# A change to a kernel

A Trainium2 kernel in Tile for eight cores. Each change is traced through the code before it is run; then its result is given, and at the end why.

## The inputs

From the reference program:

~~~python
D_MODEL = 1024
BATCH = 1
SEQ = 1024
DEPTH = 1
EPS = 1e-6
A_HEAD_DIM = 64
A_HEADS_PER_GROUP = 4
A_GROUPS = ((128, 1), (512, 4), (2048, 16))
A_HEADS = A_HEADS_PER_GROUP * len(A_GROUPS)
A_WIDTH = A_HEADS * A_HEAD_DIM
A_OUT = A_HEADS_PER_GROUP * A_HEAD_DIM
A_ROT_DIM = A_HEAD_DIM // 4
A_ROPE_THETA = 500000.0
B_HEADS = 8
B_NOPE = 64
B_ROPE = 32
B_QK = B_NOPE + B_ROPE
B_V = 64
B_Q_RANK = 512
B_KV_RANK = 256
B_ROPE_THETA = 10000.0
B_BLOCK = 128
B_OUT = B_HEADS * B_V
D_FF = 4 * D_MODEL
IN_A = 3 * A_WIDTH
IN_B = B_Q_RANK + B_KV_RANK + B_ROPE
IN_G = 2 * D_MODEL
IN_TOTAL = IN_A + IN_B + IN_G
kernel_name = "hybrid_dilated_swa_mla_block"
_drawn_inputs = setup_float32
def setup_float32(seed: int = 0) -> dict:
    key = jax.random.key(0)
    ks = jax.random.split(key, 18)
    f = jnp.float32
    def w(k, shape):
        return jax.random.normal(k, shape, f) * (shape[0] ** -0.5)
    def gain(k, n):
        return 1.0 + 0.05 * jax.random.normal(k, (n,), f)
    return {
        "x": jax.random.normal(ks[0], (BATCH, SEQ, D_MODEL), f),
        "norm_mix_pre": gain(ks[1], D_MODEL),
        "w_in": w(ks[2], (D_MODEL, IN_TOTAL)),
        "b_gate": 0.02 * jax.random.normal(ks[3], (IN_G,), f),
        "mla_q_norm": gain(ks[4], B_Q_RANK),
        "mla_w_uq": w(ks[5], (B_Q_RANK, B_HEADS * B_QK)),
        "mla_kv_norm": gain(ks[6], B_KV_RANK),
        "mla_w_ukv": w(ks[7], (B_KV_RANK, B_HEADS * (B_NOPE + B_V))),
        "w_o_a": w(ks[8], (A_OUT, D_MODEL)),
        "w_o_b": w(ks[9], (B_OUT, D_MODEL)),
        "w_out": w(ks[10], (D_MODEL, D_MODEL)),
        "norm_mix_post": gain(ks[11], D_MODEL),
        "norm_mlp_pre": gain(ks[12], D_MODEL),
        "w_ff1": w(ks[13], (D_MODEL, D_FF)),
        "w_ff2": w(ks[14], (D_FF, D_MODEL)),
        "norm_mlp_post": gain(ks[15], D_MODEL),
    }
def setup_float32(seed=0):
    import zlib
    import numpy as np
    out = dict(_drawn_inputs(seed))
    spreads = {}
    factors = {'b_gate': 8.0}
    for name, (base, spread) in spreads.items():
        noise = np.random.default_rng([zlib.crc32(name.encode()), seed]).standard_normal(out[name].shape)
        drawn = base * np.exp(spread * noise) if base else spread * noise
        out[name] = __import__('jax').numpy.asarray(drawn.astype(out[name].dtype))
    for name, factor in factors.items():
        out[name] = (out[name] * factor).astype(out[name].dtype)
    return out
def setup_inputs():
    return {k: jnp.asarray(v).astype(jnp.bfloat16) for k, v in setup_float32(0).items()}
~~~

## The kernel

This version passes the check below.

~~~python
import ml_dtypes
import numpy as np
from contextlib import ExitStack
import concourse.bass as bass
import concourse.tile as tile
from concourse import mybir
from concourse.kernels.custom_comms.operand import DstId, remote_transfer
from concourse.libnrt import PhysicalAddress, get_dma_mask_from_physical, logical_to_physical_core_id
from concourse.masks import make_identity
F32 = mybir.dt.float32
BF16 = mybir.dt.bfloat16
ACT = mybir.ActivationFunctionType
ALU = mybir.AluOpType
AX = mybir.AxisListType
P = 128
NC = 8
EPS = 1e-6
ALL = ("core_a", "core_b", "hbm")
NEG = -1.0e30
GROUPS = [list(range(NC))]
WIN = (0, 24, 56, 80)
QS = [min(max(16 * b - 8, 0), 96) for b in range(8)]
def input_shard_spec() -> dict[str, tuple]:
    return {
        "mla_w_uq": (None, ALL),
        "mla_w_ukv": (None, ALL),
        "w_ff1": (None, "hbm"),
        "w_ff2": ("hbm", None),
    }
def _tables():
    tok = np.arange(1024, dtype=np.float64)
    fa = 500000.0 ** (-(np.arange(8) * 2.0 / 16))
    fb = 10000.0 ** (-(np.arange(16) * 2.0 / 32))
    aa = (tok[:, None].astype(np.float32) * fa.astype(np.float32)[None]).astype(np.float64)
    ab = (tok[:, None].astype(np.float32) * fb.astype(np.float32)[None]).astype(np.float64)
    cs = np.concatenate(
        [np.cos(aa), np.sin(aa), 0.125 * np.cos(aa), 0.125 * np.sin(aa), np.cos(ab), np.sin(ab)], axis=1
    )
    cs = cs.reshape(128, 8, 64).transpose(1, 0, 2).astype(np.float32)
    order = (np.arange(128)[None, :] * 8 + np.arange(8)[:, None]).reshape(-1)
    sc = 96.0 ** -0.5
    ct = np.cos(ab[order]).T * sc
    st = np.sin(ab[order]).T * sc
    qt = np.concatenate([ct, ct, st, st], axis=0)
    masks = np.zeros((8, 128, 1408), np.float32)
    i = np.arange(128)
    r = np.arange(8)
    for c in range(8):
        t = 8 * i + c
        m0 = np.full((128, 8, 48), NEG)
        for j in range(4):
            ks = 8 * (WIN[j] + np.arange(48))[None, :] + r[:, None]
            tq = t[32 * j : 32 * j + 32]
            m0[32 * j : 32 * j + 32] = np.where(np.abs(tq[:, None, None] - ks[None]) <= 64, 0.0, NEG)
        masks[c, :, 0:384] = m0.reshape(128, 384)
        sub = 2 * i + c // 4
        k1 = 2 * i[:, None] + np.array([c // 4, 1 - c // 4])[None, :]
        masks[c, :, 384:640] = np.where(np.abs(sub[:, None, None] - k1.T[None]) <= 64, 0.0, NEG).reshape(128, 256)
        same = np.where((i[:, None] % 2) == (i[None, :] % 2), 0.0, NEG)
        masks[c, :, 640:768] = same
        for b in range(8):
            k0 = 8 * (16 * b + i % 16) + i // 16
            masks[c, :, 768 + 32 * b : 800 + 32 * b] = np.where(np.abs(k0[:, None] - t[None, QS[b] : QS[b] + 32]) <= 64, 0.0, NEG)
        masks[c, :, 1024:1280] = np.where(np.abs(k1[:, :, None] - sub[None, None, :]) <= 64, 0.0, NEG).reshape(128, 256)
        masks[c, :, 1280:1408] = same
    return cs, qt.astype(ml_dtypes.bfloat16), masks.astype(ml_dtypes.bfloat16)
def kernel(tc: tile.TileContext, ins: dict, outs: list) -> None:
    nc = tc.nc
    cs_np, qt_np, mk_np = _tables()
    cs_d = nc.inline_tensor(cs_np, name="rope_rows")
    qt_d = nc.inline_tensor(qt_np, name="rope_cols")
    mk_d = nc.inline_tensor(mk_np, name="band_masks")
    with ExitStack() as es:
        const = es.enter_context(tc.sbuf_pool(name="const", bufs=1))
        wp = es.enter_context(tc.sbuf_pool(name="wp", bufs=7))
        mm = es.enter_context(tc.psum_pool(name="mm", bufs=4))
        big = es.enter_context(tc.psum_pool(name="big", bufs=2))
        at = const
        def mm_tile(shape, dt=F32):
            return mm.tile(shape, dt, name="mm", tag="mm")
        def big_tile():
            return big.tile([P, 1024], F32, name="big", tag="big")
        def bc(ap, shape):
            return ap.to_broadcast(shape)
        warm = const.tile([P, 1], F32, name="warm")
        nc.vector.memset(warm[:], 0.0)
        nc.scalar.activation(warm[:], warm[:], ACT.Exp)
        es.enter_context(tc.manual_schedule(engines={mybir.EngineType.PE, mybir.EngineType.SP}))
        g_pre = const.tile([P, 8], BF16, name="g_pre")
        nc.scalar.dma_start(out=g_pre[:], in_=ins["norm_mix_pre"][:].rearrange("(p k) -> p k", k=8))
        SYNC = mybir.DependencyInfo(mybir.DependencyClass.Sync, mybir.DependencyReason.DATA)
        NOSYNC = mybir.DependencyInfo(mybir.DependencyClass.NoSync, mybir.DependencyReason.DATA)
        queue = []
        def wload(out, in_, after=None):
            d = nc.sync.dma_start(out=out, in_=in_)
            if len(queue) >= 3:
                tc.add_manual_dep(d.ins, queue[-3].ins.name, SYNC, reason="keep few weight loads in flight")
            if after is not None:
                tc.add_manual_dep(d.ins, after.ins.name, SYNC, reason="let the exchange go first")
            queue.append(d)
        win = ins["w_in"][:].rearrange("(p k) n -> p k n", k=8)
        def load_w(cols, src=win, after=None):
            t = wp.tile([P, 8, 512], BF16, name="w", tag="w")
            o = 0
            for a, b in cols:
                kk = 4 if b - a == 512 else 8
                for k in range(0, 8, kk):
                    wload(t[:, k : k + kk, o : o + b - a], src[:, k : k + kk, a:b], after)
                o += b - a
            return t
        def load_rows(src, lo, nk):
            t = wp.tile([P, 4, 1024], BF16, name="w", tag="w")
            for k in range(0, nk, 2):
                wload(t[:, k : k + 2, :], src.rearrange("(k p) n -> p k n", p=P)[:, lo + k : lo + k + 2, :])
            return t
        w_qc = wp.tile([P, 8, 512], BF16, name="w", tag="w")
        wload(w_qc[:, 0:2, :], win[:, 0:2, 2304:2816])
        pid = nc.sync.partition_id()
        x_sb = const.tile([P, 1024], BF16, name="x_sb")
        nc.sync.dma_start(out=x_sb[:], in_=ins["x"][0].rearrange("(i c) d -> i c d", c=NC)[:, bass.ds(pid, 1), :].squeeze(1))
        wload(w_qc[:, 2:5, :], win[:, 2:5, 2304:2816])
        wload(w_qc[:, 5:8, :], win[:, 5:8, 2304:2816])
        cs = const.tile([P, 64], F32, name="cs")
        nc.sync.dma_start(out=cs[:], in_=cs_d[bass.ds(pid, 1), :, :].squeeze(0))
        w_kv = load_w([(2816, 3104)])
        w_k = load_w([(768, 1280)])
        uq = const.tile([P, 4, 128], BF16, name="uq")
        ukv = const.tile([P, 2, 128], BF16, name="ukv")
        gq = const.tile([P, 4], BF16, name="gq")
        gkv = const.tile([P, 2], BF16, name="gkv")
        qtab = const.tile([P, 1024], BF16, name="qtab")
        with nc.allow_non_contiguous_dma(reason="small gains"):
            nc.sync.dma_start(out=uq[:, :, 0:96], in_=ins["mla_w_uq"][:].rearrange("(k p) n -> p k n", p=P))
            nc.sync.dma_start(out=ukv[:], in_=ins["mla_w_ukv"][:].rearrange("(k p) n -> p k n", p=P))
            nc.sync.dma_start(out=gq[:], in_=ins["mla_q_norm"][:].rearrange("(k p) -> p k", p=P))
            nc.sync.dma_start(out=gkv[:], in_=ins["mla_kv_norm"][:].rearrange("(k p) -> p k", p=P))
        nc.sync.dma_start(out=qtab[64:128, :], in_=qt_d[:, :])
        ident = const.tile([P, P], BF16, name="ident")
        make_identity(nc, ident[:])
        send_c = at.tile([P, 2, P], BF16, name="send_c")
        send_pe = at.tile([P, P], BF16, name="send_pe")
        send_q = at.tile([P, 4, P], BF16, name="send_q")
        send_k = at.tile([64, 8, P], BF16, name="send_k")
        send_v = [at.tile([P, 256], BF16, name=f"send_v{g}") for g in range(2)]
        kT = at.tile([97, 1024], BF16, name="kT")
        nc.vector.memset(kT[96:97, :], 1.0)
        k2a = at.tile([64, 4, P], BF16, name="k2a")
        v2 = at.tile([P, 4, P], BF16, name="v2")
        nc.vector.memset(v2[:, :, 64:128], 1.0)
        v1a = at.tile([P, 2, 4, P], BF16, name="v1a")
        nc.vector.memset(v1a[:, :, :, 64:128], 1.0)
        ones = const.tile([P, P], BF16, name="ones")
        nc.vector.memset(ones[:], 1.0)
        vb = at.tile([P, 8, 65], BF16, name="vb")
        nc.vector.memset(vb[:, :, 64:65], 1.0)
        pairs = const.tile([P, P], F32, name="pairs")
        for a in range(2):
            nc.vector.tensor_copy(pairs[:, 64 * a : 64 * a + 64], ident[:, 0:64])
            pairs_op = nc.vector.tensor_tensor(pairs[:, 64 * a : 64 * a + 64], pairs[:, 64 * a : 64 * a + 64], ident[:, 64:128], ALU.add)
        mhalf = const.tile([P, 1], F32, name="mhalf")
        nc.vector.memset(mhalf[:], -0.5)
        mone = const.tile([P, 1], F32, name="mone")
        nc.vector.memset(mone[:], -1.0)
        junk = const.tile([P, 1024], BF16, name="junk")
        def mean_sq(src, n, name, acc=None, scale=None, after=None):
            s = acc if acc is not None else const.tile([P, 1], F32, name=name)[:]
            w = src.shape[-1]
            op = nc.scalar.activation(junk[:, 0:w], src, ACT.Square, scale=n**-0.5 if scale is None else scale, accum_out=s)
            if after is not None:
                tc.add_manual_dep(op.ins, after.ins.name, NOSYNC, reason="the chunks first")
            return s
        def rpow(ms, name, eps):
            r = const.tile([P, 1], F32, name=name)
            t = const.tile([P, 1], F32, name=name + "_t")
            nc.gpsimd.tensor_scalar(t[:], ms, eps, None, ALU.add)
            nc.gpsimd.tensor_tensor(r[:], t[:], mhalf[:], ALU.pow)
            return r
        zeros = const.tile([P, 512], BF16, name="zeros")
        nc.gpsimd.memset(zeros[:], 0.0)
        def spin(n):
            pw = mm_tile([P, 512])
            for _ in range(n):
                nc.tensor.matmul(pw[:], lhsT=zeros[:, 0:P], rhs=zeros[:], start=True, stop=True)
        xr = const.tile([P, 8, P], BF16, name="xr")
        xT = const.tile([P, 8, P], BF16, name="xT")
        xs = const.tile([P, 1024], BF16, name="xs")
        def x_T(dst, src, b):
            pT = mm_tile([P, 4, P], BF16)
            for k in range(4):
                nc.tensor.transpose(pT[:, k, :], src[:, 4 * b + k :: 8], ident[:])
            return nc.vector.tensor_tensor(dst[:, 4 * b : 4 * b + 4, :], pT[:], bc(g_pre[:, 4 * b : 4 * b + 4].unsqueeze(2), [P, 4, P]), ALU.mult)
        spin(5)
        x_T(xr, x_sb, 0)
        xr_done = x_T(xr, x_sb, 1)
        msx = const.tile([P, 1], F32, name="msx")
        nc.gpsimd.tensor_scalar(msx[:], mean_sq(x_sb[:], 1024.0, "ssq_x"), EPS, None, ALU.add)
        rx = const.tile([P, 1], F32, name="rx")
        nc.gpsimd.tensor_tensor(rx[:], msx[:], mhalf[:], ALU.pow)
        eps_x = const.tile([P, 1], F32, name="eps_x")
        nc.gpsimd.tensor_scalar(eps_x[:], msx[:], EPS, None, ALU.mult)
        nc.gpsimd.tensor_scalar(cs[:, 32:64], cs[:, 32:64], rx[:], None, ALU.mult)
        xs_op = nc.vector.tensor_scalar(xs[:], x_sb[:], rx[:], None, ALU.mult)
        tc.add_manual_dep(xs_op.ins, xr_done.ins.name, NOSYNC, reason="the latents' chunks first")
        fillers = []
        def fill(n):
            while n > 0 and fillers:
                try:
                    next(fillers[0])
                    n -= 1
                except StopIteration:
                    fillers.pop(0)
        def finish(g):
            while g in fillers:
                fill(1)
        def queue_fill(g):
            fillers.append(g)
            return g
        def proj_steps(w, n, done):
            ps = mm_tile([P, 512])
            for k in range(8):
                nc.tensor.matmul(ps[:, 0:n], lhsT=xT[:, k, :], rhs=w[:, k, 0:n], start=(k == 0), stop=(k == 7))
                if k == 7:
                    done(ps)
                yield
        def proj(w, n):
            got = []
            for _ in proj_steps(w, n, got.append):
                pass
            return got[0]
        rt1 = at.tile([P, 128], F32, name="rt1")
        rt2 = at.tile([P, 128], F32, name="rt2")
        def rope(dst, src, heads, half, c_off, s_off):
            x4 = src.rearrange("p h (two f) -> p h two f", two=2)
            cc = bc(cs[:, c_off : c_off + half].unsqueeze(1).unsqueeze(1), [P, heads, 2, half])
            ss = bc(cs[:, s_off : s_off + half].unsqueeze(1).unsqueeze(1), [P, heads, 2, half])
            n = heads * 2 * half
            t1 = rt1[:, 0:n].rearrange("p (h two f) -> p h two f", two=2, f=half)
            t2 = rt2[:, 0:n].rearrange("p (h two f) -> p h two f", two=2, f=half)
            nc.vector.tensor_tensor(t1, x4, cc, ALU.mult)
            nc.vector.tensor_tensor(t2, x4, ss, ALU.mult)
            nc.vector.tensor_tensor(dst[:, :, 0:half], t1[:, :, 0, :], t2[:, :, 1, :], ALU.subtract)
            nc.vector.tensor_tensor(dst[:, :, half : 2 * half], t1[:, :, 1, :], t2[:, :, 0, :], ALU.add)
        ps = mm_tile([P, 512])
        for k in range(8):
            nc.tensor.matmul(ps[:], lhsT=xr[:, k, :], rhs=w_qc[:, k, :], start=(k == 0), stop=(k == 7))
            if k == 1:
                spin(2)
            if k in (4, 7):
                x_T(xT, xs, k // 5)
        rq = rpow(mean_sq(ps[:], 512.0, "ssq_q"), "rq", eps_x[:])
        qc = at.tile([P, 512], BF16, name="qc")
        nc.vector.tensor_scalar(qc[:], ps[:], rq[:], None, ALU.mult)
        ps = mm_tile([P, 512])
        for k in range(8):
            nc.tensor.matmul(ps[:, 0:288], lhsT=xr[:, k, :], rhs=w_kv[:, k, 0:288], start=(k == 0), stop=(k == 7))
        rkv = rpow(mean_sq(ps[:, 0:256], 256.0, "ssq_kv"), "rkv", eps_x[:])
        kvc = at.tile([P, 288], BF16, name="kvc")
        rope(kvc[:, 256:288].unsqueeze(1), ps[:, 256:288].unsqueeze(1), 1, 16, 32, 48)
        kv_op = nc.vector.tensor_scalar(kvc[:, 0:256], ps[:, 0:256], rkv[:], None, ALU.mult)
        kps = []
        ksteps = proj_steps(w_k, 512, kps.append)
        pT = mm_tile([P, 8, P], BF16)
        for k in range(4):
            nc.tensor.transpose(pT[:, k, :], qc[:, 128 * k : 128 * k + 128], ident[:])
        q_op = nc.vector.tensor_copy(send_q[:], pT[:, 0:4, :])
        tc.add_manual_dep(kv_op.ins, q_op.ins.name, NOSYNC, reason="the queries' latents first")
        for _ in range(4):
            next(ksteps)
        pK = mm_tile([P, 8, P], BF16)
        for k in range(2):
            nc.tensor.transpose(pK[:, k, :], kvc[:, 128 * k : 128 * k + 128], ident[:])
        nc.tensor.transpose(pK[64:96, 2, :], kvc[:, 256:288], ident[:])
        nc.vector.tensor_copy(send_c[:], pK[:, 0:2, :])
        ready = nc.vector.tensor_copy(send_pe[64:96, :], pK[64:96, 2, :])
        w_v = load_w([(1536, 2048)], after=ready)
        w_q0 = load_w([(0, 512)])
        w_2 = load_w([(512, 768), (1280, 1536)])
        masks = const.tile([P, 1408], BF16, name="masks")
        nc.sync.dma_start(out=masks[:], in_=mk_d[bass.ds(pid, 1), :, :].squeeze(0))
        w_v2 = load_w([(2048, 2304)])
        brow = const.tile([16, P], BF16, name="brow")
        nc.sync.dma_start(out=brow[:], in_=ins["b_gate"][:].rearrange("(n p) -> n p", p=P))
        w_g = [load_w([(3104 + 512 * j, 3616 + 512 * j)]) for j in range(4)]
        w_oa = load_rows(ins["w_o_a"][:], 0, 2)
        w_ob = load_rows(ins["w_o_b"][:], 0, 4)
        g_mp = const.tile([P, 1024], BF16, name="g_mp")
        nc.sync.dma_start(out=g_mp[:], in_=ins["norm_mix_post"][:].partition_broadcast(P))
        g_fp = const.tile([P, 512], BF16, name="g_fp")
        for hf in range(2):
            nc.sync.dma_start(out=g_fp[64 * hf : 64 * hf + 64, :], in_=ins["norm_mlp_post"][512 * hf : 512 * hf + 512].partition_broadcast(64))
        g_fpre = const.tile([P, 8], BF16, name="g_fpre")
        with nc.allow_non_contiguous_dma(reason="small gains"):
            nc.sync.dma_start(out=g_fpre[:], in_=ins["norm_mlp_pre"][:].rearrange("(k p) -> p k", p=P))
        w_out = [load_rows(ins["w_out"][:], 4 * j, 4) for j in range(2)]
        wf1 = ins["w_ff1"][:].rearrange("(k p) n -> p k n", p=P)
        w_f1 = [load_w([(512 * j, 512 * j + 512)], src=wf1) for j in range(4)]
        w_f2 = [load_rows(ins["w_ff2"][:], 4 * j, 4) for j in range(4)]
        def qk_rows(ps, lo, n, scale, name, coff):
            h = n // 64
            t = at.tile([P, n], BF16, name=name)
            nc.scalar.activation(t[:], ps[:, lo : lo + n], ACT.Copy, scale=scale)
            rope(t[:].rearrange("p (h e) -> p h e", e=64)[:, :, 0:16], ps[:, lo : lo + n].rearrange("p (h e) -> p h e", e=64)[:, :, 0:16], h, 8, coff, coff + 8)
            return t
        def heads_T(dst, s):
            pT = mm_tile([P, 8, P], BF16)
            n = s.shape[-1] // P
            for k in range(n):
                nc.tensor.transpose(pT[:, k, :], s[:, P * k : P * k + P], ident[:])
            nc.vector.tensor_copy(dst[0:64, 0 : 2 * n : 2, :], pT[0:64, 0:n, :])
            nc.vector.tensor_copy(dst[0:64, 1 : 2 * n : 2, :], pT[64:128, 0:n, :])
        def gather(dst, src, sem):
            inc = cc.remote_dma_broadcast_einops(dst[:].rearrange("p r s t -> p r (s t)"), src[:].rearrange("p s t -> p (s t)"), remote_sem=sem, repeat="R p f -> S p R f")
            cc.wait_inc(sem, inc, acquire=[dst[:]])
            return cc.triggers[-1]
        qa = at.tile([64, 12, P], BF16, name="qa")
        rows = {}
        def fill_q0(ps):
            rows["q0"] = qk_rows(ps, 0, 512, 0.125, "q01", 16)
        def fill_2(ps):
            rows["q2"] = qk_rows(ps, 0, 256, 0.125, "q2", 16)
            rows["k2"] = qk_rows(ps, 256, 256, 1.0, "k2", 0)
        def fill_v2(ps):
            nc.scalar.activation(v2[:, :, 0:64], ps[:, 0:256].rearrange("p (h e) -> p h e", e=64), ACT.Copy)
        gates = at.tile([P, 16, P], BF16, name="gates")
        bg = const.tile([P, 16], F32, name="bg")
        def gate_steps(j):
            if j == 0:
                pb = mm_tile([P, 16], BF16)
                nc.tensor.transpose(pb[:], brow[:], ident[0:16, 0:16])
                nc.vector.tensor_scalar(bg[:], pb[:], 0.5, None, ALU.mult)
            ps = mm_tile([P, 4, P])
            for m in range(4):
                for k in range(8):
                    nc.tensor.matmul(ps[:, m, :], lhsT=w_g[j][:, k, P * m : P * m + P], rhs=xT[:, k, :], start=(k == 0), stop=(k == 7))
                    if k == 3:
                        yield
                if m == 3:
                    for q in range(4):
                        n = 4 * j + q
                        nc.scalar.activation(gates[:, n, :], ps[:, q, :], ACT.Tanh, scale=0.5, bias=bg[:, n : n + 1])
                yield
        ev_c = at.tile([P, 8, 2, P], BF16, name="ev_c")
        ev_q = at.tile([P, 8, 4, P], BF16, name="ev_q", tag="evq")
        ev_k = at.tile([64, 8, 4, P], BF16, name="ev_k", tag="t16")
        ev_v = at.tile([P, 8, 256], BF16, name="ev_v", tag="t8")
        k1p = at.tile([64, 4, P], BF16, name="k1p")
        v1p = at.tile([P, 256], BF16, name="v1p")
        v0a = at.tile([P, 8, 4, P], BF16, name="v0a")
        for _ in ksteps:
            pass
        kT_pe = kT[64:96, :].rearrange("p (r t) -> p r t", t=P)
        ctx = ExitStack()
        cc = ctx.enter_context(tc.collective(replica_groups=GROUPS, shared_outs=[ev_c[:], kT_pe, ev_q[:], ev_k[:], ev_v[:], k1p[:], v1p[:]], sems=7))
        gather(ev_q, send_q, cc.sems[0])
        gather(ev_c, send_c, cc.sems[1])
        inc = cc.remote_dma_broadcast_einops(kT_pe, send_pe[64:96, :], remote_sem=cc.sems[2], repeat="R p f -> S p R f")
        cc.wait_inc(cc.sems[2], inc, acquire=[kT_pe])
        def gather_kv(after):
            inc = cc.remote_dma_broadcast_einops(ev_k[:].rearrange("p r s t -> p r (s t)"), send_k[:, 0:4, :].rearrange("p s t -> p (s t)"), remote_sem=cc.sems[3], repeat="R p f -> S p R f")
            tc.add_manual_dep(cc.triggers[-1].ins, after.ins.name, SYNC, reason="weights go first")
            cc.wait_inc(cc.sems[3], inc, acquire=[ev_k[:]])
            inc = cc.remote_dma_broadcast_einops(
                ev_v[:].rearrange_multi_partition("(r q) b f -> r q b f", r=8),
                send_v[0][:].rearrange_multi_partition("(b q) f -> b q f", b=8),
                remote_sem=cc.sems[4],
                repeat="R b q f -> S R q b f",
            )
            tc.add_manual_dep(cc.triggers[-1].ins, after.ins.name, SYNC, reason="weights go first")
            cc.wait_inc(cc.sems[4], inc, acquire=[ev_v[:]])
            for arm in tc.SwitchCoreId([mybir.EngineType.Pool], n=128):
                to = logical_to_physical_core_id(arm.logical ^ 4, 0, trn_type="TRN2")
                pa = PhysicalAddress.from_phys(to)
                mask = get_dma_mask_from_physical(arm.pa.phys, to)
                for sem, src, dst in ((cc.sems[5], send_k[:, 4:8, :].rearrange("p s t -> p (s t)"), k1p[:].rearrange("p s t -> p (s t)")), (cc.sems[6], send_v[1][:], v1p[:])):
                    cc.remote_dma_fused([remote_transfer(dst_ids=[DstId(rid=pa.rid, pnc=pa.pnc)], dma_engine_mask=mask, remote_sem=sem.sem, src=src, dst=dst)])
                for sem, dst in ((cc.sems[5], k1p), (cc.sems[6], v1p)):
                    cc.wait_inc(sem, bin(mask).count("1"), acquire=[dst[:]], expected_ns=3000)
        k01 = qk_rows(kps[0], 0, 512, 1.0, "k01", 0)
        spin(2)
        heads_T(send_k, k01)
        spin(2)
        g1_ = nc.vector.tensor_tensor(uq[:, :, 0:96], uq[:, :, 0:96], bc(gq[:].unsqueeze(2), [P, 4, 96]), ALU.mult)
        nc.vector.tensor_scalar(uq[:, :, 96:112], uq[:, :, 80:96], -1.0, None, ALU.mult)
        nc.vector.tensor_copy(uq[:, :, 112:128], uq[:, :, 64:80])
        g2_ = nc.vector.tensor_tensor(ukv[:], ukv[:], bc(gkv[:].unsqueeze(2), [P, 2, P]), ALU.mult)
        for g in (g1_, g2_):
            tc.add_manual_dep(g.ins, ready.ins.name, mybir.DependencyInfo(mybir.DependencyClass.NoSync, mybir.DependencyReason.DATA), reason="latents first")
        qT = at.tile([97, 1024], BF16, name="qT")
        rp = at.tile([P, 512], BF16, name="rp")
        for hf in range(2):
            sl = slice(512 * hf, 512 * hf + 512)
            if hf:
                ps = mm_tile([P, 512])
                for k in range(2):
                    for h2 in range(2):
                        nc.tensor.matmul(ps[64 * h2 : 64 * h2 + 64, :], lhsT=ukv[:, k, 0:64], rhs=ev_c[:, 4 * h2 : 4 * h2 + 4, k, :], start=(k == 0), stop=(k == 1))
                for h2 in range(2):
                    nc.scalar.activation(kT[0:64, 512 * h2 : 512 * h2 + 512], ps[64 * h2 : 64 * h2 + 64, :], ACT.Copy)
            ps = mm_tile([P, 512])
            for k in range(4):
                nc.tensor.matmul(ps[:], lhsT=uq[:, k, :], rhs=ev_q[:, 4 * hf : 4 * hf + 4, k, :], start=(k == 0), stop=(k == 3))
            nc.scalar.activation(qT[0:64, sl], ps[0:64, :], ACT.Copy, scale=96.0 ** -0.5)
            nc.vector.tensor_tensor(rp[64:128, :], ps[64:128, :], qtab[64:128, sl], ALU.mult)
            nc.vector.tensor_tensor(qT[64:96, sl], rp[64:96, :], rp[96:128, :], ALU.add)
        queue_fill(proj_steps(w_q0, 512, fill_q0))
        queue_fill(proj_steps(w_2, 512, fill_2))
        queue_fill(proj_steps(w_v2, 256, fill_v2))
        for j in range(4):
            queue_fill(gate_steps(j))
        zm = at.tile([P, 8], BF16, name="zm")
        pta = at.tile([P, 8, 1024], BF16, name="pta")
        pt = [pta[:, 4 * hf : 4 * hf + 4, :].rearrange("p a (b q) -> p (a b) q", b=2) for hf in range(2)]
        om = at.tile([P, 8, 64], BF16, name="om")
        rl = at.tile([P, 8], F32, name="rl")
        def mla_s(t):
            sp = big_tile()
            for n in range(2):
                nc.tensor.matmul(sp[:, 512 * n : 512 * n + 512], lhsT=qT[0:96, P * t : P * t + P], rhs=kT[0:96, 512 * n : 512 * n + 512], start=True, stop=True)
            return nc.vector.tensor_reduce(zm[:, t : t + 1], sp[:], axis=AX.X, op=ALU.max, negate=True)
        def mla_max(hf):
            ps = mm_tile([P, 4, P])
            for t in range(4):
                nc.tensor.matmul(ps[96:97, t, :], lhsT=zm[:, 4 * hf + t : 4 * hf + t + 1], rhs=ident[:], start=True, stop=True)
            row = ps[96:97, :, :].rearrange("p a b -> p (a b)")
            if hf == 0:
                nc.scalar.activation(qT[96:97, 0:512], row, ACT.Copy)
            else:
                nc.vector.tensor_copy(qT[96:97, 512:1024], row)
        def mla_st(hf, kt):
            ps = mm_tile([P, 512])
            nc.tensor.matmul(ps[:], lhsT=kT[:, P * kt : P * kt + P], rhs=qT[:, 512 * hf : 512 * hf + 512], start=True, stop=True)
            nc.scalar.activation(pt[hf][:, kt, :], ps[:], ACT.Exp)
        def mla_pv(hf, t, po):
            for kt in range(8):
                nc.tensor.matmul(po[:, t, 0:65], lhsT=pt[hf][:, kt, P * t : P * t + P], rhs=vb[:, kt, :], start=(kt == 0), stop=(kt == 7))
        def mla_norm(hf, po):
            nc.vector.reciprocal(rl[:, 4 * hf : 4 * hf + 4], po[:, :, 64:65].squeeze(2))
            nc.vector.tensor_tensor(om[:, 4 * hf : 4 * hf + 4, :], po[:, :, 0:64], bc(rl[:, 4 * hf : 4 * hf + 4].unsqueeze(2), [P, 4, 64]), ALU.mult)
        def mla_st2(hf, kt):
            ps = big_tile()
            for b in range(2):
                nc.tensor.matmul(ps[:, 512 * b : 512 * b + 512], lhsT=kT[:, P * (kt + b) : P * (kt + b) + P], rhs=qT[:, 512 * hf : 512 * hf + 512], start=True, stop=True)
            nc.scalar.activation(pt[hf][:, kt : kt + 2, :].rearrange("p a b -> p (a b)"), ps[:], ACT.Exp)
        mla_s(0)
        mla_s(1)
        ps = mm_tile([P, 8, 64])
        for q in range(8):
            for k in range(2):
                nc.tensor.matmul(ps[:, q, :], lhsT=ev_c[:, q, k, :], rhs=ukv[:, k, 64:128], start=(k == 0), stop=(k == 1))
        nc.scalar.activation(vb[:, :, 0:64], ps[:], ACT.Copy)
        vps = []
        vsteps = proj_steps(w_v, 512, vps.append)
        for t in (2, 3):
            for _ in range(4):
                next(vsteps)
            mla_s(t)
        for g in range(2):
            nc.scalar.activation(send_v[g][:], vps[0][:, 256 * g : 256 * g + 256], ACT.Copy)
        nc.vector.tensor_copy(v1a[:, 0, :, 0:64], send_v[1][:].rearrange("p (h e) -> p h e", e=64))
        fill(3)
        mla_max(0)
        fill(3)
        for i in range(4):
            last = mla_s(4 + i)
            if i == 1:
                gather_kv(last)
                ctx.close()
            mla_st(0, 2 * i)
            mla_st(0, 2 * i + 1)
            fill(1)
        fill(2)
        mla_max(1)
        fill(4)
        po = mm_tile([P, 4, P])
        for i in range(4):
            mla_st2(1, 2 * i)
            mla_pv(0, i, po)
            fill(1)
        mla_norm(0, po)
        fill(3)
        po = mm_tile([P, 4, P])
        for i in range(4):
            mla_pv(1, i, po)
        mla_norm(1, po)
        while "k2" not in rows:
            fill(1)
        heads_T(qa[:, 0:8, :], rows["q0"])
        pT = mm_tile([64, 8, P], BF16)
        for t in range(8):
            nc.tensor.transpose(pT[:, t, :], om[:, t, :], ident[:])
        ot = at.tile([64, 8, P], BF16, name="ot")
        nc.vector.tensor_copy(ot[:], pT[:])
        og = at.tile([64, 8, P], BF16, name="og")
        with tc.collective(replica_groups=GROUPS, shared_outs=[og[:]], sems=1) as cc:
            inc = cc.remote_dma_broadcast_einops(og[:], ot[:], remote_sem=cc.sems[0], rearrange="R p S f -> S p R f")
            cc.wait_inc(cc.sems[0], inc, acquire=[og[:]])
        fill(6)
        heads_T(qa[:, 8:12, :], rows["q2"])
        heads_T(k2a, rows["k2"])
        v0ones = nc.gpsimd.memset(v0a[:, :, :, 64:128], 1.0)
        tc.add_manual_dep(v0ones.ins, last.ins.name, NOSYNC, reason="latents first")
        k0a = at.tile([64, 4, 8, P], BF16, name="k0a", tag="evq")
        for h in range(4):
            nc.vector.tensor_copy(k0a[:, h, :, :].rearrange("p b (r q) -> p b r q", r=8), ev_k[:, :, h, :].rearrange("p r (b q) -> p b r q", b=8))
        k1 = [send_k[:, 4:8, :], k1p]
        vcopies = [nc.vector.tensor_copy(v1a[:, 1, :, 0:64], v1p[:].rearrange("p (h e) -> p h e", e=64))]
        for n in range(2):
            vcopies.append(nc.vector.tensor_copy(v0a[:, 4 * n : 4 * n + 4, :, 0:64], ev_v[:, 4 * n : 4 * n + 4, :].rearrange("p b (h e) -> p b h e", e=64)))
        mx = at.tile([P, 4], F32, name="mx")
        sj = at.tile([P, 2, 2, 384], BF16, name="sj")
        dg = at.tile([P, 4, P], BF16, name="dg")
        order = {}
        def dil_s(h):
            sp = big_tile()
            for j in range(4):
                nc.tensor.matmul(sp[32 * j : 32 * j + 32, 0:384], lhsT=qa[:, h, 32 * j : 32 * j + 32], rhs=ev_k[:, :, h, WIN[j] : WIN[j] + 48], start=True, stop=True)
            for t in range(2):
                nc.tensor.matmul(sp[:, 512 + P * t : 640 + P * t], lhsT=qa[:, 4 + h, :], rhs=k1[t][:, h, :], start=True, stop=True)
            nc.tensor.matmul(sp[:, 768:896], lhsT=qa[:, 8 + h, :], rhs=k2a[:, h, :], start=True, stop=True)
            red = nc.vector.tensor_tensor_reduce(
                sj[:, h % 2, :, :],
                sp[:].rearrange("p (b f) -> p b f", b=2)[:, :, 0:384],
                masks[:, 0:768].rearrange("p (b f) -> p b f", b=2),
                1.0, -3.0e38, ALU.add, ALU.max, mx[:, h : h + 1],
            )
            if h == 0:
                for v in vcopies:
                    tc.add_manual_dep(red.ins, v.ins.name, NOSYNC, reason="values first")
            if h:
                tc.add_manual_dep(red.ins, order["diag", h - 1].ins.name, NOSYNC, reason="heads in turn")
            order["diag", h] = nc.vector.tensor_scalar(dg[:, h, :], ident[:], mx[:, h : h + 1], -1.0, ALU.mult, ALU.mult)
        pod = [mm_tile([P, 2, P]) for _ in range(2)]
        oaT = at.tile([P, 2, P], BF16, name="oaT")
        pds = []
        def dil_st(h):
            pd = at.tile([P, 640], BF16, name="pd", tag="pd", bufs=3)
            ps = big_tile()
            for b in range(8):
                nc.tensor.matmul(ps[:, 32 * b : 32 * b + 32], lhsT=k0a[:, h, b, :], rhs=qa[:, h, QS[b] : QS[b] + 32], start=(b == 0), stop=False)
            for t in range(2):
                nc.tensor.matmul(ps[:, 256 + P * t : 384 + P * t], lhsT=k1[t][:, h, :], rhs=qa[:, 4 + h, :], start=False, stop=False)
            nc.tensor.matmul(ps[:, 512:640], lhsT=k2a[:, h, :], rhs=qa[:, 8 + h, :], start=True, stop=False)
            nc.tensor.matmul(ps[:, 512:640], lhsT=ones[:], rhs=dg[:, h, :], start=False, stop=True)
            for t in range(2):
                nc.tensor.matmul(ps[:, 256 + P * t : 384 + P * t], lhsT=ones[:], rhs=dg[:, h, :], start=False, stop=False)
            for b in range(8):
                nc.tensor.matmul(ps[:, 32 * b : 32 * b + 32], lhsT=ones[:], rhs=dg[:, h, QS[b] : QS[b] + 32], start=False, stop=(b == 7))
            order["dve", h] = nc.vector.tensor_tensor(ps[:, 0:640], ps[:, 0:640], masks[:, 768:1408], ALU.add)
            order["act", h] = nc.scalar.activation(pd[:], ps[:, 0:640], ACT.Exp)
            pds.append(pd)
        def dil_pv(h):
            pd = pds[h]
            out = pod[h // 2][:, h % 2, :]
            for t in range(2):
                nc.tensor.matmul(out, lhsT=v1a[:, t, h, :], rhs=pd[:, 256 + P * t : 384 + P * t], start=(t == 0), stop=False)
            nc.tensor.matmul(out, lhsT=v2[:, h, :], rhs=pd[:, 512:640], start=False, stop=False)
            for b in range(8):
                nc.tensor.matmul(out[:, QS[b] : QS[b] + 32], lhsT=v0a[:, b, h, :], rhs=pd[:, 32 * b : 32 * b + 32], start=False, stop=(b == 7))
        def dil_norm(h):
            pair, j = h // 2, h % 2
            rd = at.tile([64, P], F32, name="rd", tag="rd", bufs=2)
            nc.vector.reciprocal(rd[:], pod[pair][64:128, j, :])
            order["norm", h] = nc.vector.tensor_tensor(oaT[64 * j : 64 * j + 64, pair, :], pod[pair][0:64, j, :], rd[:], ALU.mult)
        obT = at.tile([P, 4, P], BF16, name="obT")
        m1 = at.tile([P, 8, P], BF16, name="m1")
        mixT = at.tile([P, 8, P], BF16, name="mixT")
        def mla_out(b):
            ps = mm_tile([P, 4, P])
            for m in range(4):
                for k in range(4):
                    n = P * (4 * b + m)
                    nc.tensor.matmul(ps[:, m, :], lhsT=w_ob[:, k, n : n + P], rhs=obT[:, k, :], start=(k == 0), stop=(k == 3))
            return nc.vector.scalar_tensor_tensor(m1[:, 4 * b : 4 * b + 4, :], gates[:, 8 + 4 * b : 12 + 4 * b, :], 1.0, ps[:], ALU.add, ALU.mult)
        dil_s(0)
        dil_s(1)
        fill(5)
        dil_st(0)
        dil_s(2)
        fill(5)
        dil_st(1)
        dil_pv(0)
        dil_norm(0)
        dil_s(3)
        fill(5)
        dil_st(2)
        dil_pv(1)
        dil_norm(1)
        fill(5)
        dil_st(3)
        dil_pv(2)
        dil_norm(2)
        ob0 = nc.vector.tensor_copy(obT[0:64, :, :], og[:, 0::2, :])
        ob1 = nc.scalar.activation(obT[64:128, :, :], og[:, 1::2, :], ACT.Copy)
        tc.add_manual_dep(ob0.ins, order["dve", 2].ins.name, NOSYNC, reason="after the dilated scores")
        tc.add_manual_dep(ob1.ins, order["act", 2].ins.name, NOSYNC, reason="after the dilated scores")
        fill(99)
        mla_out(0)
        dil_pv(3)
        dil_norm(3)
        late = mla_out(1)
        oas = [mm_tile([P, 4, P]) for _ in range(2)]
        for k, b in ((0, 0), (0, 1), (1, 0), (1, 1)):
            for m in range(4):
                n = P * (4 * b + m)
                nc.tensor.matmul(oas[b][:, m, :], lhsT=w_oa[:, k, n : n + P], rhs=oaT[:, k, :], start=(k == 0 and m == 0), stop=(k == 1 and m == 3))
        before = order["norm", 3]
        for b in range(2):
            if b:
                tc.add_manual_dep(late.ins, before.ins.name, NOSYNC, reason="parts in turn")
                before = late
            for m in (0, 2):
                n = 4 * b + m
                part = mixT[:, n : n + 2, :]
                one = nc.vector.scalar_tensor_tensor(part, gates[:, n : n + 2, :], 1.0, oas[b][:, m : m + 2, :], ALU.add, ALU.mult)
                if b + m:
                    tc.add_manual_dep(one.ins, before.ins.name, NOSYNC, reason="parts in turn")
                before = nc.vector.tensor_tensor(part, part, m1[:, n : n + 2, :], ALU.add)
        ssy = const.tile([P, 2], F32, name="ssy")
        yg = const.tile([P, 1024], F32, name="yg", tag="t8")
        h1 = const.tile([P, 1024], BF16, name="h1")
        pys = [mm_tile([P, 512]) for n in range(2)]
        for b in range(2):
            for n in range(2):
                for k in range(4 * b, 4 * b + 4):
                    nc.tensor.matmul(pys[n][:], lhsT=mixT[:, k, :], rhs=w_out[b][:, k - 4 * b, 512 * n : 512 * n + 512], start=(k == 0), stop=(k == 7))
        for n in range(2):
            sl = slice(512 * n, 512 * n + 512)
            py = pys[n]
            mean_sq(py[:], 1024.0, "", acc=ssy[:, n : n + 1])
            nc.vector.tensor_tensor(yg[:, sl], py[:], g_mp[:, sl], ALU.mult)
        sy = const.tile([P, 1], F32, name="sy")
        nc.gpsimd.tensor_scalar(sy[:], ssy[:, 1:2], ssy[:, 0:1], 4 * EPS, ALU.add, ALU.add)
        ry = const.tile([P, 1], F32, name="ry")
        ry_op = nc.gpsimd.tensor_tensor(ry[:], sy[:], mhalf[:], ALU.pow)
        hT = const.tile([P, 8, P], BF16, name="hT")
        g32 = const.tile([P, 8], F32, name="g32")
        g32_op = nc.gpsimd.tensor_copy(g32[:], g_fpre[:])
        tc.add_manual_dep(g32_op.ins, ry_op.ins.name, NOSYNC, reason="keeps the exchange's queue free")
        spin(6)
        pieces = ((0, 1), (1, 1), (2, 2), (4, 2), (6, 2))
        for lo, w in pieces:
            sl = slice(P * lo, P * lo + P * w)
            nc.vector.scalar_tensor_tensor(h1[:, sl], yg[:, sl], ry[:], x_sb[:, sl], ALU.mult, ALU.add)
        def h_chunks():
            def piece(lo, w):
                pT = mm_tile([P, 2, P], BF16)
                for k in range(w):
                    nc.tensor.transpose(pT[:, k, :], h1[:, P * (lo + k) : P * (lo + k + 1)], ident[:])
                for k in range(w):
                    c = lo + k
                    order["hT"] = nc.scalar.activation(hT[:, c, :], pT[:, k, :], ACT.Copy, scale=g32[:, c : c + 1])
            piece(*pieces[0])
            for n, (lo, w) in enumerate(pieces):
                if n + 1 < len(pieces):
                    piece(*pieces[n + 1])
                yield from range(lo, lo + w)
        mh = const.tile([P, 1], F32, name="mh")
        rm = const.tile([P, 2], F32, name="rm")
        rh2s, m2 = rm[:, 0:1], rm[:, 1:2]
        sets = ((0, 64), (64, 32), (96, 32))
        set_scale = [const.tile([P, 2], F32, name=f"set_scale{t}") for t in range(3)]
        h1r = [const.tile([P, 8 * rows], BF16, name=f"h1r{t}") for t, (lo, rows) in enumerate(sets)]
        g_fq = const.tile([P, 256], BF16, name="g_fq")
        quads = const.tile([P, P], F32, name="quads")
        def row_norm():
            nc.gpsimd.tensor_scalar(mh[:], mean_sq(h1[:], 1024.0, "ssq_h", after=order["hT"]), EPS, None, ALU.add)
            nc.gpsimd.tensor_tensor(m2, mh[:], mh[:], ALU.mult)
            nc.gpsimd.tensor_tensor(rh2s, mh[:], mone[:], ALU.pow)
            last = nc.gpsimd.tensor_scalar(rh2s, rh2s, 1.0 / 32.0, None, ALU.mult)
            for q in range(4):
                part = slice(32 * q, 32 * q + 32)
                h = 64 * (q // 2)
                one = nc.gpsimd.tensor_tensor(quads[:, part], pairs[:, 0:32], pairs[:, 32:64], ALU.add)
                tc.add_manual_dep(one.ins, last.ins.name, NOSYNC, reason="later")
                one = nc.gpsimd.tensor_copy(g_fq[part, :], g_fp[h : h + 32, 256 * (q % 2) : 256 * (q % 2) + 256])
                tc.add_manual_dep(one.ins, last.ins.name, NOSYNC, reason="later")
            for t, (lo, rows) in enumerate(sets):
                tok = slice(lo, lo + rows)
                w = 8 * rows
                for q in range(P // rows):
                    part = slice(rows * q, rows * q + rows)
                    nc.vector.tensor_copy(set_scale[t][part, :], rm[tok, :])
                    nc.vector.tensor_copy(h1r[t][part, :], h1[tok, w * q : w * q + w])
        def pair_send(cc, sem, dst, src):
            for arm in tc.SwitchCoreId([mybir.EngineType.Pool], n=128):
                to = logical_to_physical_core_id(arm.logical ^ 1, 0, trn_type="TRN2")
                pa = PhysicalAddress.from_phys(to)
                cc.remote_dma_fused(
                    [
                        remote_transfer(
                            dst_ids=[DstId(rid=pa.rid, pnc=pa.pnc)],
                            dma_engine_mask=get_dma_mask_from_physical(arm.pa.phys, to),
                            remote_sem=sem.sem,
                            src=src,
                            dst=dst,
                        )
                    ]
                )
        hP = const.tile([P, 8, P], BF16, name="hP")
        fP = const.tile([P, 1024], BF16, name="fP")
        fS = const.tile([P, 1024], BF16, name="fS")
        ffa = const.tile([P, 2, 16, P], BF16, name="ffa", tag="t16")
        ff = [ffa[:, s, :, :] for s in range(2)]
        def ff1(s, js, src, chunks=None):
            ps = [mm_tile([P, 4, P]) for _ in js]
            for k in chunks or range(8):
                for n, j in enumerate(js):
                    for m in range(4):
                        nc.tensor.matmul(ps[n][:, m, :], lhsT=w_f1[j][:, k, P * m : P * m + P], rhs=src[:, k, :], start=(k == 0 and m == 0), stop=(k == 7 and m == 3))
            for n, j in enumerate(js):
                rl_ = const.tile([P, 4, P], BF16, name="relu", tag="relu", bufs=2)
                nc.scalar.activation(rl_[:], ps[n][:], ACT.Relu)
                nc.vector.tensor_tensor(ff[s][:, 4 * j : 4 * j + 4, :], rl_[:], rl_[:], ALU.mult)
        every = pta
        cc = es.enter_context(tc.collective(replica_groups=GROUPS, shared_outs=[hP[:], fP[:], every[:]], sems=5))
        if True:
            ff1(0, (0, 1), hT, h_chunks())
            pair_send(cc, cc.sems[0], hP[:].rearrange("p k t -> p (k t)"), hT[:].rearrange("p k t -> p (k t)"))
            cc.wait_inc(cc.sems[0], 16, acquire=[hP[:]], expected_ns=3000)
            row_norm()
            ff1(0, (2,), hT)
            for j in range(4):
                ff1(1, (j,), hP)
            ff1(0, (3,), hT)
            for n in range(2):
                sl = slice(512 * n, 512 * n + 512)
                pp = mm_tile([P, 512])
                for m in range(16):
                    nc.tensor.matmul(pp[:], lhsT=ff[1][:, m, :], rhs=w_f2[m // 4][:, m % 4, sl], start=(m == 0), stop=(m == 15))
                if n == 0:
                    nc.vector.tensor_copy(fS[:, sl], pp[:])
                else:
                    nc.scalar.activation(fS[:, sl], pp[:], ACT.Copy)
            pair_send(cc, cc.sems[1], fP[:], fS[:])
            cc.wait_inc(cc.sems[1], 16, acquire=[fP[:]], expected_ns=3000)
        tiles = [every[:, :, 0:512], every[:, :, 512:768], every[:, :, 768:1024]]
        pfs = [mm_tile([P, 8 * rows]) for lo, rows in sets]
        ssfs, fgs = [], []
        def own_mm(t, lhsT, rhs, **kw):
            lo, rows = sets[t]
            w = 8 * rows
            for q in range(P // rows):
                nc.tensor.matmul(pfs[t][rows * q : rows * q + rows, :], lhsT=lhsT[:, lo : lo + rows], rhs=rhs[:, w * q : w * q + w], tile_position=(0, rows * q), **kw)
        def own_ff2(t, ms):
            for m in ms:
                own_mm(t, ff[0][:, m, :], w_f2[m // 4][:, m % 4, :], start=(m == 0), stop=False)
        def own_sum(t):
            own_mm(t, ident, fP, start=False, stop=True)
            ssfs.append(mean_sq(pfs[t][:], 1024.0, f"ssf{t}", scale=set_scale[t][:, 0:1]))
        def own_send(t):
            w = 8 * sets[t][1]
            pt_ = mm_tile([P, 1])
            nc.tensor.matmul(pt_[:], lhsT=(quads if t else pairs)[:], rhs=ssfs[t], start=True, stop=True)
            sa = const.tile([P, 1], F32, name=f"sa{t}")
            sa_op = nc.vector.tensor_scalar(sa[:], pt_[:], EPS, set_scale[t][:, 1:2], ALU.add, ALU.mult)
            ra = const.tile([P, 1], F32, name=f"ra{t}")
            nc.gpsimd.tensor_tensor(ra[:], sa[:], mhalf[:], ALU.pow)
            fg = const.tile([P, w], F32, name=f"fg{t}")
            fg_op = nc.vector.tensor_tensor(fg[:], pfs[t][:], (g_fq if t else g_fp)[:], ALU.mult)
            tc.add_manual_dep(fg_op.ins, sa_op.ins.name, NOSYNC, reason="the root's chain first")
            nc.vector.scalar_tensor_tensor(tiles[t][:, 0, :], fg[:], ra[:], h1r[t][:], ALU.mult, ALU.add)
            for arm in tc.SwitchCoreId([mybir.EngineType.Pool], n=256):
                rank = arm.logical % NC
                first = arm.logical - rank
                phys = [logical_to_physical_core_id(first + q, arm.node_id_4, trn_type="TRN2") for q in range(NC)]
                masks_to_0 = [get_dma_mask_from_physical(q, phys[0]) for q in phys]
                pa = PhysicalAddress.from_phys(phys[0])
                if rank:
                    cc.remote_dma_fused(
                        [
                            remote_transfer(
                                dst_ids=[DstId(rid=pa.rid, pnc=pa.pnc)],
                                dma_engine_mask=masks_to_0[rank],
                                remote_sem=cc.sems[2 + t].sem,
                                src=tiles[t][:, 0, :],
                                dst=tiles[t][:, rank, :],
                            )
                        ]
                    )
                else:
                    inc = sum(bin(q).count("1") for q in masks_to_0[1:])
                    cc.wait_inc(cc.sems[2 + t], inc, acquire=[tiles[t][:, 1:8, :]], expected_ns=3000)
        own_ff2(0, range(16))
        own_sum(0)
        own_ff2(1, range(4))
        own_send(0)
        own_ff2(1, range(4, 16))
        own_sum(1)
        own_ff2(2, range(6))
        own_send(1)
        own_ff2(2, range(6, 16))
        own_sum(2)
        own_send(2)
        orow = outs[0][0].rearrange("(i r) d -> i r d", r=8)
        for place in tc.Switch({mybir.EngineType.SP: pid}, NC):
            if place:
                continue
            for t, (lo, rows) in enumerate(sets):
                w = 8 * rows
                for q in range(P // rows):
                    nc.sync.dma_start(out=orow[lo : lo + rows, :, w * q : w * q + w], in_=tiles[t][rows * q : rows * q + rows, :, :])
~~~

## The check

Each version is built for the chip and then run in the instruction-level simulator with its race detector on. The run must end, and the outputs must be finite and agree with the reference within bounds. A version can fail by a data race, a semaphore race, a deadlock, NaN or inf, wrong values, a read of memory that it has not written, or a refusal by the build. The simulator fills memory that was never written with NaN and refuses most reads of bytes that still belong to an earlier tile. Tile gives a tile its slot at its first write; tiles of one tag take their slots in the order in which the code first writes them, while other ready work may be reordered; a deadlock over slots is found when the kernel is built.

## Change 1, to the kernel above

~~~diff
--- before.py
+++ after.py
@@ -657,8 +657,8 @@
         mh = const.tile([P, 1], F32, name="mh")
         rm = const.tile([P, 2], F32, name="rm")
         rh2s, m2 = rm[:, 0:1], rm[:, 1:2]
-        sets = ((0, 64), (64, 32), (96, 32))
-        set_scale = [const.tile([P, 2], F32, name=f"set_scale{t}") for t in range(3)]
+        sets = tuple((32 * t, 32) for t in range(4))
+        set_scale = [const.tile([P, 2], F32, name=f"set_scale{t}") for t in range(4)]
         h1r = [const.tile([P, 8 * rows], BF16, name=f"h1r{t}") for t, (lo, rows) in enumerate(sets)]
         g_fq = const.tile([P, 256], BF16, name="g_fq")
         quads = const.tile([P, P], F32, name="quads")
@@ -712,7 +712,7 @@
                 nc.scalar.activation(rl_[:], ps[n][:], ACT.Relu)
                 nc.vector.tensor_tensor(ff[s][:, 4 * j : 4 * j + 4, :], rl_[:], rl_[:], ALU.mult)
         every = pta
-        cc = es.enter_context(tc.collective(replica_groups=GROUPS, shared_outs=[hP[:], fP[:], every[:]], sems=5))
+        cc = es.enter_context(tc.collective(replica_groups=GROUPS, shared_outs=[hP[:], fP[:], every[:]], sems=6))
         if True:
             ff1(0, (0, 1), hT, h_chunks())
             pair_send(cc, cc.sems[0], hP[:].rearrange("p k t -> p (k t)"), hT[:].rearrange("p k t -> p (k t)"))
@@ -733,7 +733,7 @@
                     nc.scalar.activation(fS[:, sl], pp[:], ACT.Copy)
             pair_send(cc, cc.sems[1], fP[:], fS[:])
             cc.wait_inc(cc.sems[1], 16, acquire=[fP[:]], expected_ns=3000)
-        tiles = [every[:, :, 0:512], every[:, :, 512:768], every[:, :, 768:1024]]
+        tiles = [every[:, :, 256 * t : 256 * t + 256] for t in range(4)]
         pfs = [mm_tile([P, 8 * rows]) for lo, rows in sets]
         ssfs, fgs = [], []
         def own_mm(t, lhsT, rhs, **kw):
@@ -750,13 +750,13 @@
         def own_send(t):
             w = 8 * sets[t][1]
             pt_ = mm_tile([P, 1])
-            nc.tensor.matmul(pt_[:], lhsT=(quads if t else pairs)[:], rhs=ssfs[t], start=True, stop=True)
+            nc.tensor.matmul(pt_[:], lhsT=quads[:], rhs=ssfs[t], start=True, stop=True)
             sa = const.tile([P, 1], F32, name=f"sa{t}")
             sa_op = nc.vector.tensor_scalar(sa[:], pt_[:], EPS, set_scale[t][:, 1:2], ALU.add, ALU.mult)
             ra = const.tile([P, 1], F32, name=f"ra{t}")
             nc.gpsimd.tensor_tensor(ra[:], sa[:], mhalf[:], ALU.pow)
             fg = const.tile([P, w], F32, name=f"fg{t}")
-            fg_op = nc.vector.tensor_tensor(fg[:], pfs[t][:], (g_fq if t else g_fp)[:], ALU.mult)
+            fg_op = nc.vector.tensor_tensor(fg[:], pfs[t][:], g_fq[:], ALU.mult)
             tc.add_manual_dep(fg_op.ins, sa_op.ins.name, NOSYNC, reason="the root's chain first")
             nc.vector.scalar_tensor_tensor(tiles[t][:, 0, :], fg[:], ra[:], h1r[t][:], ALU.mult, ALU.add)
             for arm in tc.SwitchCoreId([mybir.EngineType.Pool], n=256):
@@ -780,22 +780,16 @@
                 else:
                     inc = sum(bin(q).count("1") for q in masks_to_0[1:])
                     cc.wait_inc(cc.sems[2 + t], inc, acquire=[tiles[t][:, 1:8, :]], expected_ns=3000)
-        own_ff2(0, range(16))
-        own_sum(0)
-        own_ff2(1, range(4))
-        own_send(0)
-        own_ff2(1, range(4, 16))
-        own_sum(1)
-        own_ff2(2, range(6))
-        own_send(1)
-        own_ff2(2, range(6, 16))
-        own_sum(2)
-        own_send(2)
+        for t in range(4):
+            own_ff2(t, range(8))
+            if t:
+                own_send(t - 1)
+            own_ff2(t, range(8, 16))
+            own_sum(t)
+        own_send(3)
         orow = outs[0][0].rearrange("(i r) d -> i r d", r=8)
         for place in tc.Switch({mybir.EngineType.SP: pid}, NC):
             if place:
                 continue
             for t, (lo, rows) in enumerate(sets):
-                w = 8 * rows
-                for q in range(P // rows):
-                    nc.sync.dma_start(out=orow[lo : lo + rows, :, w * q : w * q + w], in_=tiles[t][rows * q : rows * q + rows, :, :])
+                nc.sync.dma_start(out=orow[lo : lo + rows, :, :].rearrange("i r (q c) -> q i r c", q=4), in_=tiles[t].rearrange("(q i) r c -> q i r c", q=4))
~~~

### Trace

1. The diff, hunk by hunk.
   - `sets` becomes (0,32), (32,32), (64,32), (96,32). `set_scale` and `h1r` become four tiles each, and `h1r[t]` is [128, 256].
   - `sems=5` becomes `sems=6`.
   - `tiles` becomes four column slices of `every`, 256 wide.
   - `own_send` uses only `quads` and `g_fq`. `pairs` and `g_fp` are no longer read there.
   - The order of `own_ff2`, `own_sum` and `own_send` becomes a loop over four sets. `pfs` holds four tiles of tag `mm`, which has `bufs=4`, and there are four `pt_` tiles.
   - The output goes from nested copies, one per q, to one DMA per set with both sides rearranged to four dims.

2. `row_norm` with the new sets.
   - For t=0, `tok` is 0..31, w=256 and q runs 0..3. `h1r[0][32q:32q+32]` takes `h1[0:32, 256q:256q+256]`.
   - For t=2, `tok` is 64..95, and t=3 ends at 128.
   - `set_scale[t][part, :]` is filled for all four quarters from `rm[tok, :]`, so all 128 partitions are written before `mean_sq` and `sa` read them.
   - `h1r` took 1024+512+512 bytes per partition and now takes 4×512, so its total is unchanged.

3. Do `quads` and `g_fq` serve t=0?
   - `pairs[p,c]` is 1 where p and c agree modulo 64.
   - Adding its columns 0..31 and 32..63 gives 1 where p and c agree modulo 32, copied into four column blocks. That sums the four quarters of one token, which is what a 32-row set needs.
   - For q=3, `g_fq[96:128]` takes `g_fp[64:96, 256:512]`. That half of `g_fp` was loaded from gain entry 512, so the columns are gains 768..1023.
   - Both are written in `row_norm`, ahead of `own_send(0)`. The operands match.

4. `own_mm` in a 32-row set.
   - The output is `pfs[t][32q:32q+32, :]` with `tile_position=(0, 32q)`. It takes lhsT columns lo..lo+31 and rhs columns 256q..256q+255.
   - Output size is 256×4 = 1024 bytes, inside one bank.
   - For m=0 every q issues `start=True`. The PSUM page of the Trainium skill states that this clears the bank only in the quadrants written, so q=1 does not clear the bits of q=0.
   - `own_sum` adds `fP` through `ident` with `start=False`. The accumulation is complete.

5. Can four `pfs` plus a `pt_` lock four `mm` slots?
   - First writes come in the order pfs0, pfs1, pt0, pfs2, pt1, pfs3, pt2, pt3, since a slot is taken at first write.
   - pfs0, pfs1, pt0 and pfs2 fill four slots. pt1 needs one more, and pt0 is freed by `sa0` and pfs0 by `fg0`. Both need only pt0 and earlier work.
   - pfs3 comes after pt1, and pfs1 is freed by `fg1`, which follows `sa1` and pt1.
   - pt2 and pt3 find pt1 and pfs2 retiring in the same way. There is no cycle even though PE is kept in program order.

6. Semaphores and the exchange.
   - `cc.sems[2 + t]` reaches index 5 at t=3, and `sems=6` gives 0..5.
   - Each set has its own semaphore, so no increment can meet another set's wait.
   - Rank r writes `tiles[t][:, r, :]`, at columns 256t..256t+255 of row r. For t=1 and r=7 that is columns 256..511 of row 7, disjoint from the other sets.
   - On rank 0 the wait may hold the Pool queue, and the later `ra` waits behind it. The seven senders' Pool arms need nothing from rank 0's later work, so the wait is met.

7. The output DMA, destination side.
   - `orow[lo:lo+32, :, :]` is [32, 8, 1024]. After `"i r (q c) -> q i r c"` it is [4, 32, 8, 256], with element steps 256, 8192, 1024 and 1.
   - None of these neighbouring dims merge (32×8192 is not 256, and 8×1024 ends where i starts but q lies outside). At most i and r merge, since 8×1024 = 8192, leaving [4, 256, 256].
   - This is DRAM, where any stepping is an address, and the elements are named once.

8. The same DMA, SBUF side.
   - `tiles[t].rearrange("(q i) r c -> q i r c", q=4)` starts from [128, 8, 256] and splits dim 0, the partitions, in two.
   - The row of `every` is 8×1024 elements, so dim 0 steps 32 rows with count 4, and dim 1 steps one whole row with count 32. Then come 8 of step 1024 and 256 of step 1.
   - The removed lines used `tiles[t][rows * q : rows * q + rows, :, :]`, where the partition was dim 0 alone.
   - Is a partition step in dim 1 legal? The DMA page of the Trainium skill states that an SBUF-side pattern whose non-leading dim steps whole partitions is mis-addressed: the partition comes from dim 0 only, and later steps run on inside that partition.
   - Here that would read partitions 0, 32, 64 and 96 at offsets up to 31×16384 = 507904 bytes past the tile, beyond the 224 KiB partition.

9. Could something on the page close this?
   - The exemption for a shape-register walk covers only a destination, and this is a source.
   - Merging q and i back into 128 partitions would restore dim 0, but the destination cannot merge q with i (step 7), so the two sides do not reduce to a common form. With i and r merged on the DRAM side and q with i on the SBUF side, a common split needs q, i, r and c, which is four dims.
   - The passing kernel splits partitions elsewhere only through a separate name: `ev_v[:].rearrange_multi_partition("(r q) b f -> r q b f", r=8)`. There it feeds the remote broadcast, not a plain `dma_start`. The plain `rearrange` calls on SBUF tiles there leave the partition dim whole.
   - That separate call suggests that the plain one does not take a partition split. The code of `rearrange` and of the DMA builder is not printed, so this is an inference.

10. Weighing.
   - The arithmetic of the four sets, the slots and the semaphores all close.
   - The one open place is the `in_` operand of the last `nc.sync.dma_start`, which is reached on every schedule. It either meets a builder check on a partition split or a four-dim pattern, or is accepted and read by flat addressing, or runs outside the tile.
   - A build refusal is the first thing that could be met and is the likeliest failure. If the builder accepts the pattern and the simulator addresses it flatly, the values would be right and the version would pass.

Verdict before the run: the build refuses it (chance of passing: 35 in 100).

### Result

The version read memory that it had not written, or went out of bounds.

~~~text
concourse.bass_interp.WorkerFailure: Worker process crashed during simulation: 1 (exit code 1)
Worker 1 raised ValueError: pta_416: access pattern [[262144, 4], [1024, 256], [1, 256]] at element offset 0, with 2-byte elements, spans bytes [0, 522752) of each partition, counted from the tensor's first byte there, but the tensor's bytes there are [0, 16384). On trn2 a run past the end does not wrap into the next partition: it lands on whatever is allocated after the tensor in the same one. Keep the access inside the tensor, or allocate one tensor that covers the whole range
~~~

## Trying a fix

Step 8 found this. For `tiles[0]`, 262144 is 32 rows of 8192 elements. [1024, 256] is `i` merged with `r`, so partition steps sit outside dim 0, and (255×1024 + 256)×2 = 522752 bytes passes 16384. Each output DMA needs its partitions in dim 0.

~~~diff
--- before.py
+++ after.py
@@ -793,3 +793,5 @@
                 continue
             for t, (lo, rows) in enumerate(sets):
-                nc.sync.dma_start(out=orow[lo : lo + rows, :, :].rearrange("i r (q c) -> q i r c", q=4), in_=tiles[t].rearrange("(q i) r c -> q i r c", q=4))
+                w = 8 * rows
+                for q in range(P // rows):
+                    nc.sync.dma_start(out=orow[lo : lo + rows, :, w * q : w * q + w], in_=tiles[t][rows * q : rows * q + rows, :, :])
~~~

Each source now takes 32 partitions in dim 0, then 8 by 256 elements inside the 16384-byte row, and its destination has the same shape. Four sets times four quarters give sixteen DMAs and cover all 1024 columns once. The build already accepted four sets, their slots and six semaphores. The remaining risk is a race or wrong values that the early crash hid, which the recounted arithmetic makes small. Chance of passing: 90 in 100.

The patched version passed the check.

The pass confirms that the output pattern was the fault. Nothing else that the check covers fails with four sets and six semaphores; the patched version was not run on a chip. The patch cures the fault: each source has its partitions in dim 0 and stays inside the row. It gives up only the one-DMA-per-set form, with sixteen output DMAs in place of four. The printed code shows no other plain DMA with this split.

## Why change 1 failed

The DMA page of the Trainium skill gives the deciding rule: an SBUF-side DMA pattern takes its partition from dim 0 alone, and later steps run on inside that partition's row. Before the change the loop over `q` kept to it, since `tiles[t][rows * q : rows * q + rows, :, :]` leaves the partitions whole in dim 0.

The fault is real on a chip: the page reports such a DMA building and running on trn2 with wrong addresses. Here 31 of every 32 rows of the output would not come from the intended partitions.

The trace in hindsight. Step 8 reached the cause, including the right offset, 31 × 16384 = 507904 bytes, though that counts from the tile's start and not past its end. Step 10 then ranked it wrongly: "A build refusal is the first thing that could be met and is the likeliest failure". The build accepted the split, and the simulator refused the access. Step 10 also left room for a simulator that addresses the pattern flatly; the message shows that this one counts the later dims inside one partition, as the cited page says the chip does. The out-of-bounds result followed from step 8's own number.

Step 7 says "None of these neighbouring dims merge", which is false: `i` and `r` do, as its next sentence allows. Step 9 errs on the folding. It has the SBUF side merge q with i, while the row pitch 8 × 1024 = 8192 lets `i` and `r` fold there as well, so both sides reduce to three dims of counts 4, 256 and 256 and no four-dim split is needed. Its inference from `rearrange_multi_partition` was wrong: the pattern in the message is one that the plain `rearrange` built by splitting the partitions.

Step 6 says the wait "may hold the Pool queue". By default `cc.wait_inc` executes nothing and holds no engine; later accesses of `tiles[t][:, 1:8, :]` wait. The semaphore conclusion stands without that claim, and the patched version passed with all six semaphores.

To carry over. When a change alters the SBUF-side pattern of a plain `dma_start`, for example by splitting the partition dim with `rearrange`, write out its [step, count] pairs: only dim 0 may step partitions, and the span of the later dims must stay inside the tensor's bytes in one partition. The page exempts only a destination walked through a DGE shape register, which may step partitions in later dims.
